# A change to a kernel

A Trainium2 kernel in Tile. Each change is traced through the code before it is run; then its result is given, and at the end why.

## The inputs

From the reference program:

~~~python
D_MODEL = 1024
BATCH = 1
SEQ = 256
DEPTH = 2
N_MEM = 256
EPS = 1e-6
ROPE_THETA = 10000.0
Q_BLOCK = 128
HY_CH = D_MODEL // 2
HY_ORDER = 2
HY_EMB = 33
HY_BANDS = (HY_EMB - 1) // 2
HY_FFN = 64
HY_FAST_PCT = 0.3
HY_SLOW_PCT = 1.5
HY_TARGET = 1e-2
MLA_HEADS = 8
MLA_NOPE = 64
MLA_ROPE = 32
MLA_V = 64
MLA_QK = MLA_NOPE + MLA_ROPE
MLA_Q_RANK = D_MODEL // 4
MLA_KV_RANK = D_MODEL // 8
IN_EVEN = (HY_ORDER + 1) * HY_CH + MLA_Q_RANK + MLA_KV_RANK + MLA_ROPE
MIX_EVEN = HY_CH + MLA_HEADS * MLA_V
DIFF_HEADS = 8
DIFF_HD = D_MODEL // DIFF_HEADS // 2
SUBLN_EPS = 1e-5
X_HEADS = 4
X_HD = D_MODEL // X_HEADS
D_FF = 4 * D_MODEL
N_EVEN = (DEPTH + 1) // 2
N_ODD = DEPTH // 2
kernel_name = "hybrid_hyena_mla_diffattn_encoder"
~~~

The reference program's inputs, by name, type and shape:

~~~text
x: float32 [1, 256, 1024]
mem: float32 [1, 256, 1024]
ev_w_in: float32 [1, 1024, 1952]
ev_conv_w: float32 [1, 3, 1536]
ev_conv_b: float32 [1, 1536]
hy_w1: float32 [1, 33, 64]
hy_b1: float32 [1, 64]
hy_w2: float32 [1, 64, 64]
hy_b2: float32 [1, 64]
hy_w3: float32 [1, 64, 2048]
hy_freq: float32 [1, 64]
hy_skip: float32 [1, 2, 512]
mla_q_norm: float32 [1, 256]
mla_w_uq: float32 [1, 256, 768]
mla_kv_norm: float32 [1, 128]
mla_w_ukv: float32 [1, 128, 1024]
ev_w_out: float32 [1, 1024, 1024]
od_w_qkv: float32 [1, 1024, 3072]
dif_lq1: float32 [1, 64]
dif_lk1: float32 [1, 64]
dif_lq2: float32 [1, 64]
dif_lk2: float32 [1, 64]
dif_subln: float32 [1, 128]
od_w_out: float32 [1, 1024, 1024]
norm_mix: float32 [2, 1024]
norm_cross: float32 [2, 1024]
norm_mlp: float32 [2, 1024]
xa_wq: float32 [2, 1024, 1024]
xa_wkv: float32 [2, 1024, 2048]
xa_wo: float32 [2, 1024, 1024]
mlp_up: float32 [2, 1024, 4096]
mlp_down: float32 [2, 4096, 1024]
mem_norm: float32 [1024]
final_norm: float32 [1024]
~~~

## The kernel

This version passes the check below. Parts that the changes do not touch are left out, as marked.

~~~python
import math
from contextlib import ExitStack
import numpy as np
import concourse.bass as bass
import concourse.tile as tile
from concourse import mybir
from concourse._compat import with_exitstack
F32 = mybir.dt.float32
BF16 = mybir.dt.bfloat16
F32R = mybir.dt.float32r
AF = mybir.ActivationFunctionType
ALU = mybir.AluOpType
AX = mybir.AxisListType
P = 128
D = 1024
EPS = 1e-6
SUBLN_EPS = 1e-5
LAM_INIT = 0.8 - 0.6 * math.exp(-0.3)
TWO_PI = 2.0 * math.pi
MAGIC = 12582912.0
C1 = 6.28125
C2 = float(np.float32(TWO_PI - C1))
C3 = float(np.float32(TWO_PI - C1 - C2))
PI_LO = 3.1415925
@with_exitstack
def tile_encoder(ctx: ExitStack, tc: tile.TileContext, a: dict, out: bass.AP):
    nc = tc.nc
    PSUM = bass.MemoryType.PSUM
    count = [0]
    def T(pool, shape, dt, tag, **kw):
        count[0] += 1
        return pool.tile(shape, dt, tag=tag, name=f"{tag}_{count[0]}", **kw)
    def pool(name, stack=ctx, **kw):
        return stack.enter_context(tc.tile_pool(name=name, bufs=1, **kw))
    cst = pool("cst")
    ps = pool("ps", space=PSUM)
    ring = pool("ring")
    wp = pool("wp")
    cur = {}
    def hb():
        return T(ps, [P, 512], F32, "h", bufs=4)
    def wk():
        return T(ps, [P, 512], F32, "b", bufs=3)
    def fl():
        return T(ps, [P, 512], F32, "f", bufs=1)
    def t8(dt=F32):
        return T(ring, [P, 2048], dt, "t8", bufs=4)
    def t4(dt=F32):
        return T(ring, [P, 1024], dt, "t4", bufs=3)
    def t2(n=512, dt=F32):
        return T(cur["pool"], [P, 512], dt, "t2", bufs=cur["n2"])[:, :n]
    def pair2():
        return v3(t2(dt=F32R), 2), v3(t2(dt=F32R), 2)
    def h2(n=512):
        return T(ep, [P, 512], F32, "h2", bufs=8)[:, :n]
    def col(n=1):
        return T(cst, [P, n], F32, f"col{n}", bufs=16)
    def v3(t, k):
        return t.rearrange("p (k n) -> p k n", k=k)
    def weight(src, cols=1024, side=False, gi=None, nk=2):
        p_, x, nr, nw = (rp, "f", 2, 2) if side else (wp, "w", 4, 5)
        raw = T(p_, [P, 1024], F32, x + "raw", bufs=nr)[:, :cols]
        hi = T(p_, [P, 1024], F32R, x + "hi", bufs=nw)[:, :cols]
        lo = T(p_, [P, 1024], F32R, x + "lo", bufs=nw)[:, :cols]
        nc.sync.dma_start(raw, src)
        if gi is None:
            split(hi, lo, raw)
            return hi, lo
        gi, k0 = gi
        for k in range(nk):
            g = gcol[:, gi, k0 + k:k0 + k + 1]
            h_, l_, r_ = (v3(z, nk)[:, k, :] for z in (hi, lo, raw))
            nc.scalar.activation(h_, r_, AF.Identity, bias=zero, scale=g)
            nc.vector.scalar_tensor_tensor(l_, r_, g, h_.bitcast(F32), op0=ALU.mult, op1=ALU.subtract)
        return hi, lo
    def split(hi, lo, src):
        nc.scalar.copy(hi, src)
        nc.vector.tensor_tensor(lo, src, hi.bitcast(F32), op=ALU.subtract)
    def mm3(o, l, r, first, last):
        (lh, ll), (rh, rl) = l, r
        nc.tensor.matmul(o, lh, rh, start=first, stop=False)
        nc.tensor.matmul(o, lh, rl, start=False, stop=False)
        nc.tensor.matmul(o, ll, rh, start=False, stop=last)
    es = ExitStack()
    ep = pool("ep", es)
    cur.update(pool=ep, n2=4)
    xv = a["x"].rearrange("(m two) d -> two m d", two=2)
    def load_x(dst):
        for t in range(2):
            nc.sync.dma_start(dst[t], xv[t])
    def const(p_, name, shape, src=None):
        t = T(p_, shape, F32, name)
        nc.sync.dma_start(t, a[name] if src is None else src)
        return t
    ones = T(ep, [1, P], F32, "ones")
    nc.gpsimd.memset(ones, 1.0)
    grow = t4()[0:1]
    nc.sync.dma_start(grow, a["gains"][0:1])
    xt = [t4(), t4()]
    load_x(xt)
    def gain(src):
        g = t4()
        nc.sync.dma_start(g, src.partition_broadcast(P))
        return g
    g_mix0 = [hb(), hb()]
    for c in range(2):
        nc.tensor.matmul(g_mix0[c], ones, grow[:, c * 512:(c + 1) * 512], start=True, stop=True)
    pack = const(cst, "cpack", [P, 184])
    ident = pack[:, :128]
    gcol = pack[:, 128:].rearrange("p (g k) -> p g k", k=8)
    packe = const(ep, "pack", [P, 435])
    conv = packe[:, :48].rearrange("p (j c) -> p j c", j=4)
    fb = packe[:64, 48:51]
    w1 = packe[:33, 51:115]
    w2 = packe[:64, 115:179]
    featsT = packe[:33, 179:435]
    mhalf = T(cst, [P, 2], F32, "mhalf")
    nc.gpsimd.memset(mhalf, -0.5)
    zero = T(cst, [P, 1], F32, "zero")
    nc.gpsimd.memset(zero, 0.0)
    junk = T(cst, [P, D], BF16, "junk")
    def rstd_of(ssq, n, dim, eps):
        r = col(n)
        nc.gpsimd.tensor_scalar(r, ssq, 1.0 / dim, eps, op0=ALU.mult, op1=ALU.add)
        r2 = col(n)
        nc.gpsimd.tensor_tensor(r2, r, mhalf[:, :n], op=ALU.pow)
        return r2
    def tr_split(x, h, t, c, bank=wk):
        b = bank()
        for k in range(4):
            nc.tensor.transpose(b[:, k * P:(k + 1) * P], x[:, k * P:(k + 1) * P], ident)
        sl = (slice(None), slice(4 * c, 4 * c + 4), slice(t * P, (t + 1) * P))
        split(h[0][sl], h[1][sl], v3(b, 4))
    def normed_T(xs, g, h, bank=wk):
        rs = []
        for i, x in enumerate(xs):
            ssq = col()
            if i < 2:
                nc.scalar.activation(junk, x, AF.Square, accum_out=ssq)
            else:
                nc.vector.scalar_tensor_tensor(junk, x, 1.0, x, op0=ALU.mult, op1=ALU.mult, accum_out=ssq)
            rs.append(rstd_of(ssq, 1, D, EPS))
        for t, x in enumerate(xs):
            for c in range(2):
                xc = x[:, c * 512:(c + 1) * 512]
                nc.vector.scalar_tensor_tensor(xc, xc, rs[t], g[c], op0=ALU.mult, op1=ALU.mult)
        for t, x in enumerate(xs):
            for c in range(2):
                tr_split(x[:, c * 512:(c + 1) * 512], h, t, c, bank)
    class Gained:
        def __init__(self, bank=wk):
            self.bank = bank
            self.h = [v3(t8(F32R), 8) for _ in range(2)]
            self.ssq = col(2)
        def take(self, t, c):
            xc = xt[t][:, c * 512:(c + 1) * 512]
            tr_split(xc, self.h, t, c, self.bank)
            if c == 1:
                nc.scalar.activation(junk, xt[t], AF.Square, accum_out=self.ssq[:, t:t + 1])
    def proj_x(h, half, k0, nk, n, banks, first, last):
        hh, hl = h
        wh, wl = (v3(z[:, :nk * n], nk) for z in half)
        for k in range(nk):
            for t in range(2):
                sl = (slice(None), k0 + k, slice(t * P, (t + 1) * P))
                mm3(banks[t][:, :n], (hh[sl], hl[sl]), (wh[:, k, :], wl[:, k, :]),
                    first and k == 0, last and k == nk - 1)
    def proj_xs(h, src, n, banks, gi=None):
        for q in range(4):
            w = weight(src[q], 2 * n, gi=None if gi is None else (gi, 2 * q))
            proj_x(h, w, 2 * q, 2, n, banks, q == 0, q == 3)
    def proj_w4(h, src, banks, gi):
        hh, hl = h
        for i in range(4):
            wh, wl = (v3(z, 2) for z in weight(src[i], gi=(gi, 2 * i)))
            for c in range(4):
                for k in range(2):
                    sl = (slice(None), k, slice(c * P, (c + 1) * P))
                    kk = 2 * i + k
                    mm3(banks[c // 2][:, (c % 2) * 256:(c % 2 + 1) * 256], (wh[sl], wl[sl]), (hh[:, kk, :], hl[:, kk, :]),
                        kk == 0 and c % 2 == 0, kk == 7 and c % 2 == 1)
    def proj_w(h, src, bank, side=False):
        hh, hl = h
        for i in range(2):
            wh, wl = (v3(z, 4) for z in weight(src[i], side=side))
            for c in range(2):
                for k in range(4):
                    sl = (slice(None), k, slice(c * P, (c + 1) * P))
                    kk = 4 * i + k
                    mm3(bank[:, c * 256:(c + 1) * 256], (wh[sl], wl[sl]), (hh[:, kk, :], hl[:, kk, :]),
                        kk == 0 and c == 0, kk == 7 and c == 1)
    def proj_down(h, hks, src, wks, banks, first, nxt=None, scale=None):
        ws = [weight(src[k]) for k in wks]
        n = len(wks)
        if nxt is not None:
            order = [(i, t, c) for t in range(2) for c in range(2) for i in range(n)]
        else:
            order = [(i, t, c) for i in range(n) for t in range(2) for c in range(2)]
        for i, t, c in order:
            wh, wl = ws[i]
            sl = (slice(None), hks[i], slice(t * P, (t + 1) * P))
            cs = slice(c * 512, (c + 1) * 512)
            mm3(banks[t][c], (h[0][sl], h[1][sl]), (wh[:, cs], wl[:, cs]), first and i == 0,
                nxt is not None and i == n - 1)
            if nxt is not None and i == n - 1:
                x = xt[t][:, cs]
                if scale is None:
                    nc.vector.tensor_tensor(x, banks[t][c], x, op=ALU.add)
                else:
                    nc.vector.scalar_tensor_tensor(x, banks[t][c], scale[:, t:t + 1], x, op0=ALU.mult, op1=ALU.add)
                nxt.take(t, c)
    memT = [v3(T(cst, [P, 2048], F32R, f"memT{i}"), 8) for i in range(2)]
    def mem_k(l, u):
        b = fl() if l else wk()
        proj_w(memT, a["xa_wk"][l, u], b, side=l == 1)
        k = [T(rp, [P, 2, 256], F32R, f"kTm{i}", bufs=2) for i in range(2)]
        split(k[0], k[1], v3(b, 2))
        return k
    def mem_v(l, u):
        b = fl() if l else wk()
        for i in range(2):
            wh, wl = (v3(z, 4) for z in weight(a["xa_wv"][l, u, i], side=l == 1))
            for k in range(4):
                kk = 4 * i + k
                for t in range(2):
                    sl = (slice(None), kk, slice(t * P, (t + 1) * P))
                    mm3(b[:, t * 256:(t + 1) * 256], (memT[0][sl], memT[1][sl]), (wh[:, k, :], wl[:, k, :]),
                        kk == 0 and t == 0, kk == 7 and t == 1)
        v = [T(rp, [P, 2, 256], F32R, f"vm{i}", bufs=2) for i in range(2)]
        split(v[0], v[1], v3(b, 2))
        return v
    def sin_of(b, bias, dst):
        y = h2(256)[:64]
        nc.vector.tensor_scalar(y, b, bias, fb[:, 2:3], op0=ALU.add, op1=ALU.mult)
        k = h2(256)[:64]
        nc.vector.tensor_scalar(k, y, 1.0 / TWO_PI, MAGIC, op0=ALU.mult, op1=ALU.add)
        nc.vector.tensor_scalar(k, k, MAGIC, None, op0=ALU.subtract)
        for c in (C1, C2, C3):
            nc.vector.scalar_tensor_tensor(y, k, -c, y, op0=ALU.mult, op1=ALU.add)
        nc.vector.tensor_scalar(y, y, PI_LO, -PI_LO, op0=ALU.min, op1=ALU.max)
        nc.scalar.activation(dst, y, AF.Sin)
    KF = []
    aT = T(ep, [64, 2, 256], F32, "aT")
    def filter_features():
        b = hb()
        nc.tensor.matmul(b[:64, :256], w1, featsT, start=True, stop=True)
        sin_of(b[:64, :256], fb[:, 0:1], aT[:, 0, :])
        b = hb()
        nc.tensor.matmul(b[:64, :256], w2, aT[:, 0, :], start=True, stop=True)
        sin_of(b[:64, :256], fb[:, 1:2], aT[:, 1, :])
    def filters(o, bank=hb):
        w3 = t4()[:64]
        nc.sync.dma_start(w3, a["hy_w3"][:, o * 1024:(o + 1) * 1024])
        sd = []
        for j in range(2):
            hw = []
            for d in range(2):
                b = bank()
                nc.tensor.matmul(b, aT[:, 1, j * P:(j + 1) * P], w3[:, d * 512:(d + 1) * 512], start=True, stop=True)
                w = h2()
                nc.vector.tensor_tensor(w, b, win[:, j, :], op=ALU.mult)
                hw.append(w)
            if j == 0:
                nc.vector.memset(hw[1][0:1, :], 0.0)
            d = h2()
            nc.vector.tensor_tensor(d, hw[0], hw[1], op=ALU.subtract)
            s = hw[0]
            nc.vector.tensor_tensor(s, s, hw[1], op=ALU.add)
            if j == 0:
                nc.vector.tensor_tensor(s[0:1, :], s[0:1, :], skip[o], op=ALU.add)
            sd.append((s, d))
        ks = []
        for i, (me, mo) in enumerate(((CE, CO), (SE, SO), (CE, NCO), (SE, NSO))):
            b = bank()
            nc.tensor.matmul(b, me, sd[0][i % 2], start=True, stop=False)
            nc.tensor.matmul(b, mo, sd[1][i % 2], start=False, stop=True)
            k = T(ep, [P, 512], F32, "kf", bufs=4)
            nc.scalar.copy(k, b)
            ks.append(k)
        KF.append(ks)
    def spectrum(o, z):
        kuc, kus, kvc, kvs = KF[o]
        pq = []
        for mo, kc, ks in (((CO, SO), kuc, kus), ((NCO, NSO), kvc, kvs)):
            f = []
            for i in range(2):
                b = hb()
                nc.tensor.matmul(b, (CE, SE)[i], z[0], start=True, stop=False)
                nc.tensor.matmul(b, mo[i], z[1], start=False, stop=True)
                f.append(b)
            m = []
            for x, y in ((f[0], kc), (f[1], ks), (f[0], ks), (f[1], kc)):
                r = h2()
                nc.vector.tensor_tensor(r, x, y, op=ALU.mult)
                m.append(r)
            nc.vector.tensor_tensor(m[0], m[0], m[1], op=ALU.subtract)
            nc.vector.tensor_tensor(m[2], m[2], m[3], op=ALU.add)
            pq.append(m)
        (pc, ec, ps_, es_), (qc, _, qs, _) = pq
        nc.vector.tensor_tensor(ec, pc, qc, op=ALU.add)
        nc.vector.tensor_tensor(es_, ps_, qs, op=ALU.add)
        nc.vector.tensor_tensor(pc, pc, qc, op=ALU.subtract)
        nc.vector.tensor_tensor(ps_, ps_, qs, op=ALU.subtract)
        return (ec, es_), (pc, ps_)
    def softmax_e(sc, scale=None):
        s3 = v3(sc, 2)
        nm = col(2)
        nc.vector.reduce_max(nm, s3, axis=AX.X, negate=True)
        if scale is not None:
            nc.vector.tensor_tensor(nm, nm, scale, op=ALU.mult)
        e3 = v3(t2(), 2)
        su = col(2)
        for m in range(2):
            nc.scalar.activation(e3[:, m, :], s3[:, m, :], AF.Exp, bias=nm[:, m:m + 1],
                                 scale=1.0 if scale is None else scale[:, m:m + 1], accum_out=su[:, m:m + 1])
        r = col(2)
        nc.vector.reciprocal(r, su)
        return e3, r
    def softmax(sc, scale=None):
        e3, r = softmax_e(sc, scale)
        for t in range(2):
            nc.vector.tensor_scalar(e3[:, t, :], e3[:, t, :], r[:, t:t + 1], None, op0=ALU.mult)
        return e3
    def transposed(p3, dst, lo=None):
        b3 = v3(wk(), 2)
        for t in range(2):
            for m in range(2):
                nc.tensor.transpose(b3[:, m, t * P:(t + 1) * P], p3[:, t, m * P:(m + 1) * P], ident)
        if lo is None:
            nc.scalar.copy(dst, b3)
        else:
            split(dst, lo, b3)
    h = v3(t8(F32R), 8), v3(t8(F32R), 8)
    normed_T(xt, g_mix0, h)
    def tok_major(y):
        r = []
        for t in range(2):
            b = hb()
            for c in range(4):
                nc.tensor.transpose(b[:, c * P:(c + 1) * P], y[:, c, t * P:(t + 1) * P], ident)
            z = T(ep, [P, 512], F32, "z", bufs=4)
            nc.scalar.copy(z, b)
            r.append(z)
        return r
# ... lines 345 to 352 left out
    CM, SM = rope[:, :, 0:32], rope[:, :, 32:64]
    for t in range(2):
        ln = t2()
        ssq = col(2)
# ... lines 357 to 378 left out
    hyS = {}
    def hy_chunk(u, bank=hb):
        if u % 2 == 0:
            hyS[u // 2] = T(ep, [P, 4, 256], F32, "hy", bufs=2)
        b = bank()
        proj_w(h, a["w_hy"][u], b)
        for c in range(2):
            ct = 2 * u + c
            src = b[:, c * 256:(c + 1) * 256]
            y = hyS[ct // 4][:, ct % 4, :]
            w = [conv[:, j, ct:ct + 1] for j in range(4)]
            nc.scalar.activation(y, src, AF.Identity, bias=w[3], scale=w[1])
            e, o, ye, yo = src[:, :P], src[:, P:], y[:, :P], y[:, P:]
            for dst, s, wt in ((ye, o, w[2]), (yo, e, w[0]), (ye[:, 1:], o[:, :P - 1], w[0]), (yo[:, :P - 1], e[:, 1:], w[2])):
                nc.vector.scalar_tensor_tensor(dst, s, wt, dst, op0=ALU.mult, op1=ALU.add)
# ... lines 394 to 421 left out
    for t in range(2):
        b = wk()
        sl = (slice(None), 2, slice(t * P, (t + 1) * P))
        wv = [z.rearrange("p (h d) -> p h d", d=P)[:, :, 64:] for z in (wh, wl)]
        mm3(b, (latT[0][sl], latT[1][sl]), wv, True, True)
        nc.scalar.copy(vl[t], b)
    qT = v3(t8(), 8)
    for u in range(4):
        b = wk()
        for c in range(2):
            for t in range(2):
                hd = 2 * u + c
                nc.tensor.transpose(b[:96, c * 256 + t * P:c * 256 + (t + 1) * P], qsb[t][:, hd * 96:(hd + 1) * 96], ident)
        nc.scalar.copy(qT[:96, 2 * u:2 * u + 2, :], v3(b[:96, :], 2))
    catm = [T(ep, [P, 4, 256], F32R, f"catm{i}") for i in range(2)]
    def mla_scores(hd):
        b = wk()
        for t in range(2):
            nc.tensor.matmul(b[:, t * 256:(t + 1) * 256], qT[:96, hd, t * P:(t + 1) * P], kT[:96, hd, :], start=True, stop=True)
        return softmax(b)
    def mla_out(hd, e3, ob):
        pT = v3(t2(), 2)
        transposed(e3, pT)
        r0 = 64 * (hd % 2)
        for m in range(2):
            nc.tensor.matmul(ob[r0:r0 + 64, :256], vl[m][:, hd * 64:(hd + 1) * 64], pT[:, m, :], start=m == 0, stop=m == 1)
    def mla_pair(u):
        es_ = [mla_scores(2 * u + c) for c in range(2)]
        ob = wk()
        for c in range(2):
            mla_out(2 * u + c, es_[c], ob)
        split(catm[0][:, u, :], catm[1][:, u, :], ob[:, :256])
    win = v3(t4(), 2)
    nc.sync.dma_start(win, a["c_win"])
    dft = const(ep, "c_dft", [P, 10, P])
    CE, SE, CO, SO, NCO, NSO = (dft[:, i, :] for i in range(6))
    GC = [dft[:, 6, :], dft[:, 8, :]]
    GS = [dft[:, 7, :], dft[:, 9, :]]
    skip = [h2()[0:1] for _ in range(2)]
    for o in range(2):
        nc.sync.dma_start(skip[o], a["hy_skip"][:, o, :])
    for u in range(4):
        if u:
            hy_chunk(u)
        mla_pair(u)
        if u == 1:
            filters(0)
    z0 = tok_major(hyS[0])
    x1 = tok_major(hyS[1])
    ys = spectrum(0, z0)
    filters(1, wk)
    z1 = []
    for t in range(2):
        b = hb()
        nc.tensor.matmul(b, GC[t], ys[t][0], start=True, stop=False)
        nc.tensor.matmul(b, GS[t], ys[t][1], start=False, stop=True)
        nc.vector.tensor_tensor(x1[t], b, x1[t], op=ALU.mult)
        z1.append(x1[t])
    hy_chunk(4, wk)
    hy_chunk(5, wk)
    g_mem = gain(a["gains"][6])
    mem = [t4(), t4()]
    for t in range(2):
        nc.sync.dma_start(mem[t], a["mem"][t * P:(t + 1) * P, :])
    normed_T(mem, [g_mem[:, :512], g_mem[:, 512:]], memT)
    ys = spectrum(1, z1)
    banks = [[wk(), wk()], [wk(), fl()]]
    proj_down(catm, (0, 1, 2, 3), a["w_out_ev"], (4, 5, 6, 7), banks, True)
    cat = [v3(t8(F32R), 8) for _ in range(2)]
    for u in range(2):
        b = hb()
        b4 = b.rearrange("p (c t n) -> p c t n", c=2, t=2)
        for c in range(2):
            cs = slice((2 * u + c) * P, (2 * u + c + 1) * P)
            for t in range(2):
                nc.tensor.matmul(b4[:, c, t, :], ys[t][0][:, cs], GC[t], start=True, stop=False)
                nc.tensor.matmul(b4[:, c, t, :], ys[t][1][:, cs], GS[t], start=False, stop=True)
        z = v3(h2(), 2)
        nc.vector.tensor_tensor(z, v3(b, 2), hyS[2][:, 2 * u:2 * u + 2, :], op=ALU.mult)
        split(cat[0][:, 2 * u:2 * u + 2, :], cat[1][:, 2 * u:2 * u + 2, :], z)
    xt = [t4(), t4()]
    load_x(xt)
    nxt = Gained(hb)
    proj_down(cat, (0, 1, 2, 3), a["w_out_ev"], (0, 1, 2, 3), banks, False, nxt)
    es.close()
    rp = pool("rp", reuse_waits="tile")
    cur.update(pool=rp, n2=10)
    def cross(l, cur_):
        h, ssq = cur_.h, cur_.ssq
        rs = rstd_of(ssq, 2, D, EPS)
        sc = col(2)
        nc.vector.tensor_scalar(sc, rs, 256 ** -0.5, None, op0=ALU.mult)
        cat = (v3(t8(F32R), 8), v3(t8(F32R), 8))
        e3s = {}
        qTs = {}
        def qproj(u):
            bs = [hb(), hb()]
            proj_w4(h, a["xa_wq"][l, u], bs, 2 + l)
            for i in range(2):
                qTs[2 * u + i] = pair2()
                split(*qTs[2 * u + i], v3(bs[i], 2))
        def front(hd):
            kT = mem_k(l, hd)
            if hd % 2 == 0:
                qproj(hd // 2)
            qT = qTs[hd]
            s = wk()
            for t in range(2):
                for c in range(2):
                    mm3(s[:, t * 256:(t + 1) * 256], [z[:, c, t * P:(t + 1) * P] for z in qT], [z[:, c, :] for z in kT],
                        c == 0, c == 1)
            e3s[hd] = softmax(s, sc)
        def back(hd):
            v = mem_v(l, hd)
            pT = pair2()
            transposed(e3s.pop(hd), *pT)
            ob = wk()
            for c in range(2):
                for m in range(2):
                    mm3(ob[:, c * 256:(c + 1) * 256], [z[:, m, c * P:(c + 1) * P] for z in v], [z[:, m, :] for z in pT],
                        m == 0, m == 1)
            split(cat[0][:, 2 * hd:2 * hd + 2, :], cat[1][:, 2 * hd:2 * hd + 2, :], v3(ob, 2))
        front(0)
        for hd in range(1, 4):
            front(hd)
            back(hd - 1)
        banks = [[hb(), hb()] for t in range(2)]
        def wo(hds, nxt=None):
            ks = [2 * hd + i for hd in hds for i in range(2)]
            proj_down(cat, ks, a["xa_wo"][l], ks, banks, hds[0] == 0, nxt)
        wo((0,))
        wo((1,))
        back(3)
        nxt = Gained()
        wo((2, 3), nxt)
        return nxt
    def mlp(l, cur_, nxt):
        h, ssq = cur_.h, cur_.ssq
# ... lines 560 to 562 left out
        ms = ExitStack()
        mp = pool("mp", ms, reuse_waits="tile")
        banks = [[hb(), hb()] for t in range(2)]
        NB = 8
        def up(f):
            uh = T(mp, [P, 4, 256], F32R, "uh", bufs=2)
            ul = T(mp, [P, 4, 256], F32R, "ul", bufs=2)
            bs = [wk(), wk()]
            proj_w4(h, a["mlp_up"][l, f], bs, 4 + l)
            for j in range(2):
                b = bs[j]
                r, sq = t2(), t2()
                nc.scalar.activation(r, b, AF.Relu)
                nc.vector.tensor_tensor(sq, r, r, op=ALU.mult)
                split(uh[:, 2 * j:2 * j + 2, :], ul[:, 2 * j:2 * j + 2, :], v3(sq, 2))
            return uh, ul
        def down(f, u, nxt=None):
            for ks in ([(0, 1), (2, 3)] if nxt is None else [(0, 1, 2, 3)]):
                proj_down(u, ks, a["mlp_down"][l], [4 * f + k for k in ks], banks, f == 0 and ks[0] == 0, nxt, r2)
# ... lines 582 to 592 left out
    os_ = ExitStack()
    op = pool("op", os_, reuse_waits="tile")
    lamv = const(op, "dif_l", [P, 4, 64], a["dif_l"].partition_broadcast(P))
    subln = const(op, "dif_subln", [P, 1])
# ... lines 597 to 607 left out
    h, ssq = nxt.h, nxt.ssq
    rs = rstd_of(ssq, 2, D, EPS)
    cat = (v3(t8(F32R), 8), v3(t8(F32R), 8))
    CD, SD = rope[:, :, 64:128], rope[:, :, 128:192]
    vo = [T(op, [P, 2, 512], F32, f"vo{j}") for j in range(2)]
    qkT = {}
    def qkv(j, part):
        banks = [hb(), hb()]
        proj_xs(h, a["od_w_qkv"][2 * part + j], 512, banks, 1)
        if part == 2:
            for t in range(2):
                nc.scalar.activation(vo[j][:, t, :], banks[t], AF.Identity, bias=zero, scale=rs[:, t:t + 1])
            return
        dT = T(op, [P, 4, 256], F32, f"qkT{part}", bufs=2)
        qkT[part, j] = dT
        for t in range(2):
            src = banks[t].rearrange("p (h d) -> p h d", d=64)
            r, tmp = t2(), t2()
            r3, m3 = (z.rearrange("p (h d) -> p h d", d=64) for z in (r, tmp))
            rt = rs[:, t:t + 1]
            def turned(dst, s_, tab):
                tab = tab.unsqueeze(1).to_broadcast([P, 8, tab.shape[-1]])
                nc.vector.scalar_tensor_tensor(dst, s_, rt, tab, op0=ALU.mult, op1=ALU.mult)
            turned(m3[:, :, :32], src[:, :, 32:], SD[:, t, :32])
            turned(m3[:, :, 32:], src[:, :, :32], SD[:, t, 32:])
            turned(r3, src, CD[:, t, :])
            nc.vector.tensor_tensor(r, r, tmp, op=ALU.add)
            b = wk()
            for c in range(4):
                nc.tensor.transpose(b[:, c * P:(c + 1) * P], r[:, c * P:(c + 1) * P], ident)
            nc.scalar.mul(dT[:, :, t * P:(t + 1) * P], v3(b, 4), 64 ** -0.5 if part == 0 else 1.0)
    def od_head(j, c):
        q, k = qkT[0, j], qkT[1, j]
        av = t2()
        a3 = v3(av, 2)
        es_, rs = [], []
        for m in range(2):
            b = wk()
            r0 = 64 * m
            for t in range(2):
                nc.tensor.matmul(b[:, t * 256:(t + 1) * 256], q[r0:r0 + 64, c, t * P:(t + 1) * P], k[r0:r0 + 64, c, :],
                                 start=True, stop=True)
            e3, r = softmax_e(b)
            es_.append(e3)
            rs.append(r)
        nr = col(2)
        nc.vector.tensor_scalar(nr, rs[1], nlam, None, op0=ALU.mult)
        for t in range(2):
            nc.vector.tensor_scalar(es_[0][:, t, :], es_[0][:, t, :], rs[0][:, t:t + 1], None, op0=ALU.mult)
            nc.vector.scalar_tensor_tensor(a3[:, t, :], es_[1][:, t, :], nr[:, t:t + 1], es_[0][:, t, :],
                                           op0=ALU.mult, op1=ALU.add)
        aT = v3(t2(), 2)
        transposed(a3, aT)
        ob = wk()
        ssq = col(2)
        on = v3(t2(256), 2)
        for t in range(2):
            for m in range(2):
                nc.tensor.matmul(ob[:, t * P:(t + 1) * P], aT[:, m, t * P:(t + 1) * P], vo[j][:, m, c * P:(c + 1) * P],
                                 start=m == 0, stop=m == 1)
            nc.scalar.activation(on[:, t, :], ob[:, t * P:(t + 1) * P], AF.Square, accum_out=ssq[:, t:t + 1])
        r = rstd_of(ssq, 2, P, SUBLN_EPS)
        for t in range(2):
            nc.vector.tensor_scalar(on[:, t, :], ob[:, t * P:(t + 1) * P], r[:, t:t + 1], None, op0=ALU.mult)
            nc.tensor.transpose(ob[:, 256 + t * P:256 + (t + 1) * P], on[:, t, :], ident)
        hd = 4 * j + c
        nc.scalar.activation(cat[0][:, hd, :], ob[:, 256:], AF.Identity, bias=zero, scale=gsub)
        nc.vector.scalar_tensor_tensor(cat[1][:, hd, :], ob[:, 256:], gsub, cat[0][:, hd, :].bitcast(F32),
                                       op0=ALU.mult, op1=ALU.subtract)
    def od_out(hds, nxt=None):
        proj_down(cat, hds, a["od_w_out"], hds, banks_o[0], hds[0] == 0, nxt)
    banks_o = []
    for part in range(3):
        qkv(0, part)
    for part in range(3):
        qkv(1, part)
        od_head(0, part)
    od_head(0, 3)
    od_head(1, 0)
    od_head(1, 1)
    banks_o.append([[hb(), hb()] for t in range(2)])
    od_out((0, 1))
    od_head(1, 2)
    od_out((2, 3))
    od_head(1, 3)
    nxt = Gained()
    od_out((4, 5, 6, 7), nxt)
    os_.close()
    class Final:
        def __init__(self):
            self.g = gain(a["final_norm"])
            self.ssq = [col(2), col(2)]
            self.od = out.rearrange("(m two) d -> two m d", two=2)
            self.xg = {}
        def take(self, t, c):
            xc = xt[t][:, c * 512:(c + 1) * 512]
            nc.scalar.activation(junk[:, :512], xc, AF.Square, accum_out=self.ssq[t][:, c:c + 1])
            xg = t2()
            nc.vector.tensor_tensor(xg, xc, self.g[:, c * 512:(c + 1) * 512], op=ALU.mult)
            self.xg[c] = xg
            if c == 0:
                return
            s = col()
            nc.gpsimd.tensor_tensor(s, self.ssq[t][:, 0:1], self.ssq[t][:, 1:2], op=ALU.add)
            r = rstd_of(s, 1, D, EPS)
            nc.scalar.mul(self.xg[0], self.xg[0], r)
            nc.vector.tensor_scalar(self.xg[1], self.xg[1], r, None, op0=ALU.mult)
            for c in range(2):
                nc.sync.dma_start(self.od[t][:, c * 512:(c + 1) * 512], self.xg[c])
    nxt = cross(1, nxt)
    mlp(1, nxt, Final)
def _constants():
    f = np.float32
    tok = np.concatenate([np.arange(0, 256, 2), np.arange(1, 256, 2)])
    t = np.linspace(0.0, 1.0, 256, dtype=f)[:, None]
    w = f(2.0 * math.pi / 256) * np.arange(256, dtype=f)[:, None]
    bands = np.linspace(1e-4, 15, 16, dtype=f)[None, :]
    feats = np.concatenate([t, np.cos(bands * w), -np.sin(bands * w)], axis=-1).astype(f)
    deltas = np.linspace(math.log(1e-2) / 1.5, math.log(1e-2) / 0.3, 512, dtype=f)
    win = np.exp(-t * np.abs(deltas)[None, :]).astype(f)
    ropes = []
    for dim in (32, 64):
        inv = f(10000.0) ** (-np.arange(0, dim, 2, dtype=f) / f(dim))
        ang = np.arange(256, dtype=f)[:, None] * inv[None, :].astype(f)
        c, s = np.cos(ang), np.sin(ang)
        ropes += [np.concatenate([c, c], 1), np.concatenate([-s, s], 1)]
    rope = np.concatenate(ropes, 1)[tok].reshape(2, P, 192).transpose(1, 0, 2)
    th = np.pi * (np.arange(128, dtype=np.float64) + 0.5) / 256.0
    e, o = tok[:128].astype(np.float64), tok[128:].astype(np.float64)
    fe, fo = e[:, None] * th[None, :], o[:, None] * th[None, :]
    mats = [np.cos(fe), np.sin(fe), np.cos(fo), np.sin(fo), -np.cos(fo), -np.sin(fo),
            np.cos(fe).T / 256, np.sin(fe).T / 256, np.cos(fo).T / 256, np.sin(fo).T / 256]
    dft = np.stack(mats, axis=1)
    c = {
        "c_feats": feats[tok].T,
        "c_win": win[tok].reshape(2, P, 512).transpose(1, 0, 2),
        "c_rope": rope,
        "c_dft": dft,
    }
    return {k: np.ascontiguousarray(v, dtype=f) for k, v in c.items()}
def _layout(i, c):
    def cols256(w):
        n = w.shape[-1] // 256
        return w.reshape(2, 4, P, n, 256).transpose(3, 0, 2, 1, 4).reshape(n, 2, P, 1024)
    def cols512(w):
        n = w.shape[-1] // 512
        return w.reshape(4, 2, P, n, 512).transpose(3, 0, 2, 1, 4).reshape(n, 4, P, 1024)
    def rows(w):
        return w.reshape(-1, P, 1024)
    def both(fn, w):
        return np.stack([fn(w[0]), fn(w[1])])
    w_in = i["ev_w_in"][0]
    gains = np.concatenate([i["norm_mix"], i["norm_cross"], i["norm_mlp"], i["mem_norm"][None]], 0)
    conv = np.concatenate([i["ev_conv_w"][0], i["ev_conv_b"][0][None]], 0)
    d = {
        "x": i["x"][0],
        "mem": i["mem"][0],
        "w_hy": cols256(w_in[:, :1536]),
        "w_lat": w_in[:, 1536:].reshape(4, 2, P, 416).transpose(0, 2, 1, 3).reshape(4, P, 832),
        "hy_w3": i["hy_w3"][0],
        "hy_skip": i["hy_skip"],
        "mla_q_norm": i["mla_q_norm"][0],
        "mla_kv_norm": i["mla_kv_norm"][0],
        "w_uq": i["mla_w_uq"][0].reshape(2, P, 768),
        "w_ukv": i["mla_w_ukv"][0],
        "w_out_ev": rows(i["ev_w_out"][0]),
        "od_w_qkv": cols512(i["od_w_qkv"][0]),
        "dif_l": np.stack([i["dif_lq1"][0], i["dif_lk1"][0], i["dif_lq2"][0], i["dif_lk2"][0]]),
        "dif_subln": i["dif_subln"][0][:, None],
        "od_w_out": rows(i["od_w_out"][0]),
        "gains": gains,
        "xa_wq": both(cols512, i["xa_wq"]),
        "xa_wk": both(cols256, i["xa_wkv"][:, :, :1024]),
        "xa_wv": both(cols256, i["xa_wkv"][:, :, 1024:]),
        "xa_wo": both(rows, i["xa_wo"]),
        "mlp_up": both(cols512, i["mlp_up"]),
        "mlp_down": both(rows, i["mlp_down"]),
        "final_norm": i["final_norm"],
    }
    pack = np.zeros((P, 435), np.float32)
    pack[:, :48] = conv.reshape(48, P).T
    pack[:64, 48:51] = np.stack([i["hy_b1"][0], i["hy_b2"][0], i["hy_freq"][0]], axis=1)
    pack[:33, 51:115] = i["hy_w1"][0]
    pack[:64, 115:179] = i["hy_w2"][0]
    pack[:33, 179:] = c["c_feats"]
    d["pack"] = pack
    d["cpack"] = np.concatenate([np.eye(P, dtype=np.float32), gains.reshape(56, P).T], 1)
    d["hy_skip"] = d["hy_skip"].reshape(1, 2, 512)
    return {k: np.ascontiguousarray(v) for k, v in d.items()}
def kernel(**inputs):
    import concourse.bacc as _bacc
    from concourse.bass_utils import run_bass_kernel_spmd as _run
    consts = _constants()
    data = _layout({k: np.asarray(v) for k, v in inputs.items()}, consts)
    del consts["c_feats"]
    data.update(consts)
    nc = _bacc.Bacc("TRN2", target_bir_lowering=False, num_devices=1)
    arrays, aps = {}, {}
    for name, arr in data.items():
        arrays[f"in_{name}_dram"] = arr
        aps[name] = nc.dram_tensor(f"in_{name}_dram", arr.shape, mybir.dt.from_np(arr.dtype), kind="ExternalInput").ap()
    o = nc.dram_tensor("out_0_dram", (256, D), F32, kind="ExternalOutput").ap()
    with tile.TileContext(nc) as tc:
        tile_encoder(tc, aps, o)
    r = _run(nc, [arrays], core_ids=[0])
    return r.results[0]["out_0_dram"].reshape(1, 256, D)
~~~

## The check

Each version is built for the chip and then run in the instruction-level simulator with its race detector on. The run must end, and the outputs must be finite and agree with the reference within bounds. A version can fail by a data race, a semaphore race, a deadlock, NaN or inf, wrong values, a read of memory that it has not written, or a refusal by the build. The simulator fills memory that was never written with NaN and refuses most reads of bytes that still belong to an earlier tile. Tile gives a tile its slot at its first write; tiles of one tag take their slots in the order in which the code first writes them, while other ready work may be reordered; a deadlock over slots is found when the kernel is built.

## Change 1, to the kernel above

~~~diff
--- before.py
+++ after.py
@@ -58,7 +58,7 @@
     def v3(t, k):
         return t.rearrange("p (k n) -> p k n", k=k)
     def weight(src, cols=1024, side=False, gi=None, nk=2):
-        p_, x, nr, nw = (rp, "f", 2, 2) if side else (wp, "w", 4, 5)
+        p_, x, nr, nw = (rp, "f", 2, 2) if side else (wp, "w", 4, 6)
         raw = T(p_, [P, 1024], F32, x + "raw", bufs=nr)[:, :cols]
         hi = T(p_, [P, 1024], F32R, x + "hi", bufs=nw)[:, :cols]
         lo = T(p_, [P, 1024], F32R, x + "lo", bufs=nw)[:, :cols]
@@ -226,7 +226,7 @@
                     sl = (slice(None), kk, slice(t * P, (t + 1) * P))
                     mm3(b[:, t * 256:(t + 1) * 256], (memT[0][sl], memT[1][sl]), (wh[:, k, :], wl[:, k, :]),
                         kk == 0 and t == 0, kk == 7 and t == 1)
-        v = [T(rp, [P, 2, 256], F32R, f"vm{i}", bufs=2) for i in range(2)]
+        v = [T(rp, [P, 2, 256], F32R, f"vm{i}", bufs=1) for i in range(2)]
         split(v[0], v[1], v3(b, 2))
         return v
     def sin_of(b, bias, dst):
@@ -248,6 +248,10 @@
         b = hb()
         nc.tensor.matmul(b[:64, :256], w2, aT[:, 0, :], start=True, stop=True)
         sin_of(b[:64, :256], fb[:, 1:2], aT[:, 1, :])
+    def halves(be, bo, u, v):
+        nc.scalar.copy(v, bo)
+        nc.vector.tensor_tensor(u, be, v, op=ALU.add)
+        nc.vector.tensor_tensor(v, be, v, op=ALU.subtract)
     def filters(o, bank=hb):
         w3 = t4()[:64]
         nc.sync.dma_start(w3, a["hy_w3"][:, o * 1024:(o + 1) * 1024])
@@ -270,32 +274,34 @@
                 nc.vector.tensor_tensor(s[0:1, :], s[0:1, :], skip[o], op=ALU.add)
             sd.append((s, d))
         ks = []
-        for i, (me, mo) in enumerate(((CE, CO), (SE, SO), (CE, NCO), (SE, NSO))):
-            b = bank()
-            nc.tensor.matmul(b, me, sd[0][i % 2], start=True, stop=False)
-            nc.tensor.matmul(b, mo, sd[1][i % 2], start=False, stop=True)
-            k = T(ep, [P, 512], F32, "kf", bufs=4)
-            nc.scalar.copy(k, b)
-            ks.append(k)
+        for i in range(2):
+            be, bo = bank(), bank()
+            nc.tensor.matmul(be, (CE, SE)[i], sd[0][i], start=True, stop=True)
+            nc.tensor.matmul(bo, (CO, SO)[i], sd[1][i], start=True, stop=True)
+            ku, kv = (T(ep, [P, 512], F32, "kf", bufs=4) for _ in range(2))
+            halves(be, bo, ku, kv)
+            ks += [ku, kv]
         KF.append(ks)
     def spectrum(o, z):
-        kuc, kus, kvc, kvs = KF[o]
+        f = []
+        for i in range(2):
+            be, bo = hb(), hb()
+            nc.tensor.matmul(be, (CE, SE)[i], z[0], start=True, stop=True)
+            nc.tensor.matmul(bo, (CO, SO)[i], z[1], start=True, stop=True)
+            fu, fv = h2(), h2()
+            halves(be, bo, fu, fv)
+            f += [fu, fv]
         pq = []
-        for mo, kc, ks in (((CO, SO), kuc, kus), ((NCO, NSO), kvc, kvs)):
-            f = []
-            for i in range(2):
-                b = hb()
-                nc.tensor.matmul(b, (CE, SE)[i], z[0], start=True, stop=False)
-                nc.tensor.matmul(b, mo[i], z[1], start=False, stop=True)
-                f.append(b)
-            m = []
-            for x, y in ((f[0], kc), (f[1], ks), (f[0], ks), (f[1], kc)):
-                r = h2()
-                nc.vector.tensor_tensor(r, x, y, op=ALU.mult)
-                m.append(r)
-            nc.vector.tensor_tensor(m[0], m[0], m[1], op=ALU.subtract)
-            nc.vector.tensor_tensor(m[2], m[2], m[3], op=ALU.add)
-            pq.append(m)
+        for i in range(2):
+            fc, fs, kc, ks = f[i], f[2 + i], KF[o][i], KF[o][2 + i]
+            m0, m1 = h2(), h2()
+            nc.vector.tensor_tensor(m0, fc, kc, op=ALU.mult)
+            nc.vector.tensor_tensor(m1, fs, ks, op=ALU.mult)
+            nc.vector.tensor_tensor(m0, m0, m1, op=ALU.subtract)
+            nc.vector.tensor_tensor(fc, fc, ks, op=ALU.mult)
+            nc.vector.tensor_tensor(fs, fs, kc, op=ALU.mult)
+            nc.vector.tensor_tensor(fc, fc, fs, op=ALU.add)
+            pq.append((m0, m1, fc, fs))
         (pc, ec, ps_, es_), (qc, _, qs, _) = pq
         nc.vector.tensor_tensor(ec, pc, qc, op=ALU.add)
         nc.vector.tensor_tensor(es_, ps_, qs, op=ALU.add)
@@ -453,10 +459,10 @@
         split(catm[0][:, u, :], catm[1][:, u, :], ob[:, :256])
     win = v3(t4(), 2)
     nc.sync.dma_start(win, a["c_win"])
-    dft = const(ep, "c_dft", [P, 10, P])
-    CE, SE, CO, SO, NCO, NSO = (dft[:, i, :] for i in range(6))
-    GC = [dft[:, 6, :], dft[:, 8, :]]
-    GS = [dft[:, 7, :], dft[:, 9, :]]
+    dft = const(ep, "c_dft", [P, 8, P])
+    CE, SE, CO, SO = (dft[:, i, :] for i in range(4))
+    GC = [dft[:, 4, :], dft[:, 6, :]]
+    GS = [dft[:, 5, :], dft[:, 7, :]]
     skip = [h2()[0:1] for _ in range(2)]
     for o in range(2):
         nc.sync.dma_start(skip[o], a["hy_skip"][:, o, :])
@@ -505,7 +511,7 @@
     proj_down(cat, (0, 1, 2, 3), a["w_out_ev"], (0, 1, 2, 3), banks, False, nxt)
     es.close()
     rp = pool("rp", reuse_waits="tile")
-    cur.update(pool=rp, n2=10)
+    cur.update(pool=rp, n2=4)
     def cross(l, cur_):
         h, ssq = cur_.h, cur_.ssq
         rs = rstd_of(ssq, 2, D, EPS)
@@ -636,7 +642,8 @@
             for c in range(4):
                 nc.tensor.transpose(b[:, c * P:(c + 1) * P], r[:, c * P:(c + 1) * P], ident)
             nc.scalar.mul(dT[:, :, t * P:(t + 1) * P], v3(b, 4), 64 ** -0.5 if part == 0 else 1.0)
-    def od_head(j, c):
+    st = {}
+    def od_a(j, c):
         q, k = qkT[0, j], qkT[1, j]
         av = t2()
         a3 = v3(av, 2)
@@ -656,8 +663,15 @@
             nc.vector.tensor_scalar(es_[0][:, t, :], es_[0][:, t, :], rs[0][:, t:t + 1], None, op0=ALU.mult)
             nc.vector.scalar_tensor_tensor(a3[:, t, :], es_[1][:, t, :], nr[:, t:t + 1], es_[0][:, t, :],
                                            op0=ALU.mult, op1=ALU.add)
+        st[4 * j + c] = a3
+    def od_b(j, c):
+        a3 = st[4 * j + c]
         aT = v3(t2(), 2)
-        transposed(a3, aT)
+        b3 = v3(wk(), 2)
+        for t in range(2):
+            for m in range(2):
+                nc.tensor.transpose(b3[:, m, t * P:(t + 1) * P], a3[:, t, m * P:(m + 1) * P], ident)
+        nc.scalar.copy(aT, b3)
         ob = wk()
         ssq = col(2)
         on = v3(t2(256), 2)
@@ -666,30 +680,54 @@
                 nc.tensor.matmul(ob[:, t * P:(t + 1) * P], aT[:, m, t * P:(t + 1) * P], vo[j][:, m, c * P:(c + 1) * P],
                                  start=m == 0, stop=m == 1)
             nc.scalar.activation(on[:, t, :], ob[:, t * P:(t + 1) * P], AF.Square, accum_out=ssq[:, t:t + 1])
+        st[4 * j + c] = ob, ssq, on
+    def od_c(j, c):
+        hd = 4 * j + c
+        ob, ssq, on = st[hd]
         r = rstd_of(ssq, 2, P, SUBLN_EPS)
         for t in range(2):
             nc.vector.tensor_scalar(on[:, t, :], ob[:, t * P:(t + 1) * P], r[:, t:t + 1], None, op0=ALU.mult)
+        for t in range(2):
             nc.tensor.transpose(ob[:, 256 + t * P:256 + (t + 1) * P], on[:, t, :], ident)
-        hd = 4 * j + c
         nc.scalar.activation(cat[0][:, hd, :], ob[:, 256:], AF.Identity, bias=zero, scale=gsub)
         nc.vector.scalar_tensor_tensor(cat[1][:, hd, :], ob[:, 256:], gsub, cat[0][:, hd, :].bitcast(F32),
                                        op0=ALU.mult, op1=ALU.subtract)
     def od_out(hds, nxt=None):
         proj_down(cat, hds, a["od_w_out"], hds, banks_o[0], hds[0] == 0, nxt)
     banks_o = []
-    for part in range(3):
-        qkv(0, part)
-    for part in range(3):
-        qkv(1, part)
-        od_head(0, part)
-    od_head(0, 3)
-    od_head(1, 0)
-    od_head(1, 1)
+    qkv(0, 0)
+    qkv(0, 1)
+    qkv(0, 2)
+    od_a(0, 0)
+    qkv(1, 0)
+    od_b(0, 0)
+    od_a(0, 1)
+    qkv(1, 1)
+    od_c(0, 0)
+    od_b(0, 1)
+    od_a(0, 2)
+    qkv(1, 2)
+    od_c(0, 1)
+    od_b(0, 2)
+    od_a(0, 3)
+    od_c(0, 2)
+    od_b(0, 3)
+    od_a(1, 0)
+    od_c(0, 3)
+    od_b(1, 0)
+    od_a(1, 1)
+    od_c(1, 0)
+    od_b(1, 1)
+    od_a(1, 2)
+    od_c(1, 1)
+    od_b(1, 2)
+    od_a(1, 3)
+    od_c(1, 2)
+    od_b(1, 3)
+    od_c(1, 3)
     banks_o.append([[hb(), hb()] for t in range(2)])
     od_out((0, 1))
-    od_head(1, 2)
     od_out((2, 3))
-    od_head(1, 3)
     nxt = Gained()
     od_out((4, 5, 6, 7), nxt)
     os_.close()
@@ -735,7 +773,7 @@
     th = np.pi * (np.arange(128, dtype=np.float64) + 0.5) / 256.0
     e, o = tok[:128].astype(np.float64), tok[128:].astype(np.float64)
     fe, fo = e[:, None] * th[None, :], o[:, None] * th[None, :]
-    mats = [np.cos(fe), np.sin(fe), np.cos(fo), np.sin(fo), -np.cos(fo), -np.sin(fo),
+    mats = [np.cos(fe), np.sin(fe), np.cos(fo), np.sin(fo),
             np.cos(fe).T / 256, np.sin(fe).T / 256, np.cos(fo).T / 256, np.sin(fo).T / 256]
     dft = np.stack(mats, axis=1)
     c = {
~~~

### Trace

1. The diff in order.
 - `weight`: main hi and lo rings go from 5 to 6 slots (tags `whi`, `wlo`, 4 KiB each).
 - `mem_v`: `vm0` and `vm1` go from 2 slots to 1.
 - `halves` is new: one ScalarE copy from PSUM and two VectorE ops.
 - `filters`: even and odd products go to separate banks, and `kf` tiles come in the order ku, kv per i.
 - `spectrum`: four `h2` tiles hold the transforms f, then two more `h2` tiles per i hold products.
 - `dft`: 8 matrices instead of 10, with `GC`/`GS` re-indexed and `mats` shortened.
 - `n2` in `rp` goes from 10 to 4 (tag `t2`).
 - `od_head` is split into `od_a`, `od_b`, `od_c`, pipelined through `st`.

2. Weight rings. Growth is 2 × 4 KiB = 8 KiB per partition, less 1 KiB of `dft` in `ep`. `vm` and `t2` give back 4 + 12 KiB, but only in `rp`. Some `ep` allocations are left out, so the first phase's total cannot be formed. More weight slots cannot block a ring.

3. `vm` with one slot. `back(hd)` calls `mem_v`, then reads v in the `ob` matmuls. The next `mem_v` write comes after those reads in code order, and they need nothing from the next v, so one slot suffices.

4. Constants. `mats` is now cos fe, sin fe, cos fo, sin fo, then four inverses at 4 to 7. `GC` = 4 and 6, the two cosine inverses; `GS` = 5 and 7, the sines. `c_dft` is [128, 8, 128], matching the `const` shape. `NCO` and `NSO` have no printed reader left.

5. `halves` and the algebra. `nc.scalar.copy(v, bo)` reads PSUM; `u = be + v` and `v = be - v` each take one PSUM and one SBUF input. The Trainium skill allows VectorE at most one PSUM tensor input, so both are legal. `u` is written before `v` is overwritten. For i = 0, u = CE·z0 + CO·z1 and v = CE·z0 − CO·z1, equal to the removed products with `NCO`. `KF[o]` is now [kuc, kvc, kus, kvs], and `KF[o][i]`, `KF[o][2 + i]` pick cos and sin of the same half. `m0`, `m1` read fc and fs before these are overwritten. The tuple `(m0, m1, fc, fs)` fits `(pc, ec, ps_, es_)`. Values come out right.

6. `kf` slots. Four tiles per o and four slots. The tiles of o = 1 wait for the readers in `spectrum(0)`, earlier in code. That closes only if `spectrum(0)` itself finishes.

7. `h2` slots: 8, tag `h2`, pool `ep`. Question: what else holds this tag during `spectrum(0)`? `skip = [h2()[0:1] for _ in range(2)]` takes two slots, written by DMA before `filters(0)`. `skip[0]` is last read in `filters(0)`. `skip[1]` is read only by `nc.vector.tensor_tensor(s[0:1, :], s[0:1, :], skip[o], op=ALU.add)` with o = 1, in `filters(1, wk)`, after `ys = spectrum(0, z0)`. So `skip[1]` occupies one slot throughout `spectrum(0)`, leaving 7.

8. New `spectrum(0)`, in first-write order:
 - i = 0 transforms: fv, fu (2 held).
 - i = 1 transforms: fv', fu' (4 held).
 - Products for u: m0, m1 (6 held). `m1` becomes `ec` and `m0` becomes `pc`.
 - Products for v: m0' (7 held), then m1' is the eighth.
 With `skip[1]`, m1' needs a ninth slot. Can any of the seven be released before m1' is written?
 - u's m0 and m1: read or written in `ec = pc + qc`, where qc is m0' after `m0' -= m1'`. Held.
 - u's fc and fs (`ps_`, `es_`): accessed in `es_ = ps_ + qs`, where qs is the final fc'. Both also stay live as returned tiles read by the inverse matmuls. fc' can be completed only once its old value has been read for m0' and overwritten; fs' must first be read by m1'.
 - fs': an input of m1' itself. Held.
 - fc': after `fc' *= ks` it still takes `fc' += fs'`, and fs' may be overwritten by `fs' *= kc` only after m1' has read it. Held.
 - m0': waits for the subtraction of m1'. Held.
 None can go first.

9. Can `skip[1]` go early instead? Its reader needs `s = hw[0]` of `filters(1)`, an `h2` tile whose first write is `nc.vector.tensor_tensor(w, b, win[:, j, :], op=ALU.mult)`. That write comes after m1' in the tag's order, so it cannot overtake. The circle is: m1' waits for a slot; the slot of `skip[1]` waits for `filters(1)`; its `w` waits behind m1'. Reordering other work does not help, since every other holder depends on m1'.

10. The old code also wrote eight product tiles, so the count needs resolving. There the transforms stayed in `hb` banks. In the v half, m[0], m[1], m[2] made 4 + 3 = 7 held, and `m[0] -= m[1]` needed only the first two, so m[1] was released and m[3] took its slot. Seven sufficed beside `skip[1]`. The new order puts fc' and fs' into slots before m0' and m1', and loses that early release.

11. Earlier `h2` tiles: those of `filters(0)` (hw, s, d) are last read by its `be`/`bo` matmuls and are free by then. They add no pressure, but give no ninth slot either.

12. `t2` with 4 slots, cross attention. In `front(2)`, e3[1] plus four q tiles make five; the scores of head 2 free two. In `back(1)`, the held tiles are e3[1], e3[2] and q3's pair. The transposes free e3[1] for pT hi. pT lo waits for the scores of head 3, whose bank `s` follows `ob` in tag `b`. The first `ob` matmul needs only v hi and pT hi, so `ob` is opened, and `b3`, `ob`, `s` fit 3 slots. The ring can move, though narrowly.

13. Differential heads. At `od_a(0, 1)` the holders are on(0,0), e0, e1, a3: exactly 4. `od_c` of the previous head precedes each next `od_b`, which keeps this bound. Tag `b` holds one `ob` plus two score banks, 3 of 3. `st` is written by `od_a` and `od_b` before each reader. Part of `mlp` is left out and is not judged.

14. Weighing. The algebra, constants and PSUM operands hold. The shortage in `spectrum(0)` is certain on every schedule: eight live tiles plus `skip[1]` against eight slots. It lies in the first part of the kernel, and slot deadlocks are found while building. A space refusal is possible but rests on unseen allocations. The forecast is a deadlock over tag `h2`.

Verdict before the run: it deadlocks (chance of passing: 4 in 100).

### Result

The version deadlocked.

~~~text
DeadlockException: Deadlock detected!
Tile t4_272_1226 (needed by I-1228, InstDMACopy from kernel.py::491) is waiting for a slot of tag 't4' of pool 'ring' (bufs=3); all of that tag's slots are held by t4_110_509, t4_235_1029, t4_271_1224.
Tile whi_307_1329 (needed by I-1332, InstTensorCopy from kernel.py::77) is waiting for a slot of tag 'whi' of pool 'wp' (bufs=6); all of that tag's slots are held by whi_259_1084, whi_262_1114, whi_266_1155, whi_269_1185, whi_301_1317, whi_304_1323.
Tile wraw_329_1435 (needed by I-1438, InstDMACopy from kernel.py::65) is waiting for a slot of tag 'wraw' of pool 'wp' (bufs=4); all of that tag's slots are held by wraw_306_1328, wraw_309_1334, wraw_323_1423, wraw_326_1429.
Tile b_243_1048 (needed by I-1049, InstMatmult from kernel.py::263) is waiting for a slot of tag 'b' of pool 'ps' (bufs=3); all of that tag's slots are held by b_236_1031, b_238_1035, b_241_1044.
Tile h2_234_1018 (needed by I-1020, InstTensorTensor from kernel.py::299) is waiting for a slot of tag 'h2' of pool 'ep' (bufs=8); all of that tag's slots are held by h2_113_514, h2_225_995, h2_226_996, h2_229_1004, h2_230_1005, h2_231_1009, h2_232_1010, h2_233_1017.
If the tiles on a line above must be live at the same time, raise bufs= for their tag or give some of them another tag.
  line 848, in kernel: with tile.TileContext(nc) as tc:
~~~

## Trying a fix

Steps 7 to 9 found it. `h2_234` is the v half's `m1`; `h2_113` is `skip[1]`, and the other seven holders are the transforms and first three products. The `b` and `t4` lines are stalled `filters(1, wk)` and what follows it. `skip[1]` must take its slot after `spectrum(0)`.

~~~diff
--- before.py
+++ after.py
@@ -256,4 +256,6 @@
         w3 = t4()[:64]
         nc.sync.dma_start(w3, a["hy_w3"][:, o * 1024:(o + 1) * 1024])
+        skip = h2()[0:1]
+        nc.sync.dma_start(skip, a["hy_skip"][:, o, :])
         sd = []
         for j in range(2):
@@ -272,5 +274,5 @@
             nc.vector.tensor_tensor(s, s, hw[1], op=ALU.add)
             if j == 0:
-                nc.vector.tensor_tensor(s[0:1, :], s[0:1, :], skip[o], op=ALU.add)
+                nc.vector.tensor_tensor(s[0:1, :], s[0:1, :], skip, op=ALU.add)
             sd.append((s, d))
         ks = []
@@ -464,7 +466,4 @@
     GC = [dft[:, 4, :], dft[:, 6, :]]
     GS = [dft[:, 5, :], dft[:, 7, :]]
-    skip = [h2()[0:1] for _ in range(2)]
-    for o in range(2):
-        nc.sync.dma_start(skip[o], a["hy_skip"][:, o, :])
     for u in range(4):
         if u:
~~~

Each `skip` row now takes its `h2` slot inside its own `filters` call, so `spectrum(0)` has all eight slots for eight live tiles. In `filters(1, wk)` the four results, `skip` and three tiles make eight; the inverse matmuls use `hb` banks and can free the results for the later tiles. No bytes are added. The risks left are the exact count, the four `t2` slots in `cross`, and left-out lines. Chance of passing: 82 in 100.

The patched version passed the check.

The run confirms that loading each `skip` row inside its own `filters` call clears the deadlock, and that the rest of change 1 stands; the patched version was not run on a chip. The patch cures the fault and gives up the early load of both rows. "`skip[1]` must take its slot after `spectrum(0)`" is too strong: a tag of its own would also free the slot. `spectrum` still fills all eight slots.

## Why change 1 failed

The deciding rule, tiles of a tag taking slots in code order, is part of the check's description: a later tile of the tag can never pass the waiting one to let a holder go. Before the change the transforms stayed in `hb` banks, and the v half's subtraction released its `m[1]` before `m[3]` was written, so seven slots sufficed beside `skip[1]`.

On a chip. The build stops while the instructions are being ordered, so no program exists and nothing reaches a chip.

The trace in hindsight. The forecast was right, by the real cause. Steps 7 to 9 decided it, and step 10's recount also holds. One detail of step 11 is wrong: in `filters(0)` the tile `hw[1]` is last read by the VectorE add into `s`, not by a matmul, but it is free by then all the same. Step 12 leaves out the `wk` bank that `mem_k` takes for layer 0, but its slot is free again before `s` needs it. The patched version keeps `n2=4`, one `vm` slot, six weight slots and the split heads, so its pass settles the doubts of steps 2, 12, 13 and 14 for this check, space and the left-out part of `mlp` included.

To carry over. When a change adds live tiles to a ring, as here by moving values out of PSUM banks, count every live tile of that tag at each first write, including small long-lived ones such as `skip[1]`. Then check whether the last use of each holder itself depends on the waiting tile or on a later tile of the tag.
